# A change to a kernel

A Trainium2 kernel in raw Bass. Each change is traced through the code before it is run; then its result is given, and at the end why.

## The inputs

From the reference program:

~~~python
D_MODEL = 1024
BATCH = 1
SEQ = 256
DEPTH = 2
CTX_LEN = 256
GRID_W = 64
N_HEADS = 8
QK_NOPE = 64
QK_ROPE = 32
QK_DIM = QK_NOPE + QK_ROPE
V_DIM = 64
Q_LORA = 384
KV_LORA = 256
ROPE_BASE = 10000.0
Q_BLOCK = 128
ATTN_W = N_HEADS * V_DIM
ATTN_SCALE = QK_DIM ** -0.5
POOL_WINDOWS = (2, 4, 8, 16)
POOL_GROUPS = 4
POOL_GC = 128
POOL_W = POOL_GROUPS * POOL_GC
FFT_GROUPS = 4
FFT_GC = 128
FFT_W = FFT_GROUPS * FFT_GC
N_BRANCH = 3
OFF_Q = 0
OFF_KV = OFF_Q + Q_LORA
OFF_KR = OFF_KV + KV_LORA
OFF_POOL = OFF_KR + QK_ROPE
OFF_FFT = OFF_POOL + POOL_W
OFF_GATE = OFF_FFT + FFT_W
IN_COLS = OFF_GATE + N_BRANCH * D_MODEL
D_FF = 2816
N_EXPERTS = 8
TOP_K = 2
D_FF_EXPERT = 2816
N_DENSE = (DEPTH + 1) // 2
N_MOE = DEPTH // 2
EPS = 1e-6
kernel_name = "hybrid_mla_pool_fourier_moe_dit"
_drawn_inputs = setup_inputs
def setup_inputs(seed: int = 0) -> dict:
    key = jax.random.key(seed)
    ks = iter(jax.random.split(key, 40))
    D = D_MODEL
    def nrm(shape, scale):
        return jax.random.normal(next(ks), shape, jnp.float32) * scale
    def gain(shape):
        return 1.0 + nrm(shape, 0.02)
    return {
        'x': nrm((BATCH, SEQ, D), 1.0),
        'c': nrm((BATCH, D), 1.0),
        'ctx': nrm((BATCH, CTX_LEN, D), 1.0),
        'c_ctx': nrm((D,), 1.0),
        'w_mod': nrm((DEPTH, D, 6 * D), 0.5 * D ** -0.5),
        'b_mod': nrm((DEPTH, 6 * D), 0.02),
        'g_norm1': gain((DEPTH, D)),
        'w_in': nrm((DEPTH, D, IN_COLS), D ** -0.5),
        'b_gate': nrm((DEPTH, N_BRANCH * D), 0.02),
        'g_q': gain((DEPTH, Q_LORA)),
        'w_uq': nrm((DEPTH, Q_LORA, N_HEADS, QK_DIM), Q_LORA ** -0.5),
        'g_kv': gain((DEPTH, KV_LORA)),
        'w_ukv': nrm((DEPTH, KV_LORA, N_HEADS, QK_NOPE + V_DIM), KV_LORA ** -0.5),
        'w_pool': nrm((DEPTH, POOL_GROUPS, POOL_GC, POOL_GC), POOL_GC ** -0.5),
        's_pool': 1.0 + nrm((DEPTH, POOL_W), 0.1),
        'w_oa': nrm((DEPTH, ATTN_W, D), ATTN_W ** -0.5),
        'w_ob': nrm((DEPTH, POOL_W, D), POOL_W ** -0.5),
        'w_oc': nrm((DEPTH, FFT_W, D), FFT_W ** -0.5),
        'w_out': nrm((DEPTH, D, D), D ** -0.5),
        'g_norm2': gain((DEPTH, D)),
        'ffn_w1': nrm((N_DENSE, D, D_FF), D ** -0.5),
        'ffn_w3': nrm((N_DENSE, D, D_FF), D ** -0.5),
        'ffn_w2': nrm((N_DENSE, D_FF, D), D_FF ** -0.5),
        'moe_router': nrm((N_MOE, D, N_EXPERTS), D ** -0.5),
        'moe_bias': nrm((N_MOE, N_EXPERTS), 0.01),
        'moe_w1': nrm((N_MOE, N_EXPERTS, D, D_FF_EXPERT), D ** -0.5),
        'moe_w3': nrm((N_MOE, N_EXPERTS, D, D_FF_EXPERT), D ** -0.5),
        'moe_w2': nrm((N_MOE, N_EXPERTS, D_FF_EXPERT, D), D_FF_EXPERT ** -0.5),
        'g_final': gain((D,)),
    }
def setup_inputs(seed=0):
    import zlib
    import numpy as np
    out = dict(_drawn_inputs(seed))
    spreads = {}
    factors = {'ctx': 3.38,
     'g_norm1': 5.706,
     'b_gate': 8.0,
     'g_q': 8.0,
     'g_kv': 8.0,
     'g_norm2': 3.626,
     'moe_bias': 3.604,
     'g_final': 2.732}
    for name, (base, spread) in spreads.items():
        noise = np.random.default_rng([zlib.crc32(name.encode()), seed]).standard_normal(out[name].shape)
        drawn = base * np.exp(spread * noise) if base else spread * noise
        out[name] = __import__('jax').numpy.asarray(drawn.astype(out[name].dtype))
    for name, factor in factors.items():
        out[name] = (out[name] * factor).astype(out[name].dtype)
    return out
~~~

## The kernel

This version passes the check below. Parts that the changes do not touch are left out, as marked.

~~~python
import concourse.bass as bass
from concourse import mybir
from concourse.alu_op_type import AluOpType as ALU
ACT = mybir.ActivationFunctionType
F32 = mybir.dt.float32
F32R = mybir.dt.float32r
I32 = mybir.dt.int32
U32 = mybir.dt.uint32
AX = mybir.AxisListType.X
P = 128
D = 1024
KD = D // P
SEQ = 256
T = 2 * SEQ
DEPTH = 2
HEADS = 8
NOPE = 64
ROPE = 32
# ... lines 19 to 23 left out
KKV = KV_LORA // P
# ... lines 25 to 33 left out
EXPERTS = 8
EPS = 1e-6
MODS = 6 * KD
SPLIT_BLOCKS = 16
# ... lines 38 to 42 left out
DENSE_SPLIT = 2
TILES = ["kv0", "kv1", "kr", "q0", "q1", "q2"] + [f"fft{g}" for g in range(GROUPS)] + [f"pool{g}" for g in range(GROUPS)]
NT = len(TILES)
# ... lines 46 to 52 left out
CHUNKS = FF // CW
# ... lines 54 to 57 left out
LINE = 512
# ... lines 59 to 62 left out
def split_stream():
    tiles = []
    for layer in range(DEPTH):
        tiles += [(("in", layer, j), KD) for j in range(NT)]
        tiles += [(("gate", layer, m), KD) for m in range(KD * BRANCHES)]
        tiles += [(("out", layer, j), KD) for j in range(KD)]
        if layer == 0:
            for half, ks in enumerate(DOWN):
                tiles += [((name, i), KD) for i in ks for name in ("upg", "upu")]
                tiles += [(("down", half, j), len(ks)) for j in range(KD)]
    return tiles
TOGETHER = [(("in", layer, 0), ("in", layer, 1)) for layer in range(DEPTH)] + [(("upg", 0), ("upu", 0))]
class Walk:
    def __init__(self):
        self.first, self.step, at, ends = {}, {}, 0, set()
        for key, n in split_stream():
# ... lines 79 to 81 left out
            self.first[key], self.step[key] = start, step
            at += n
            last = start + step * (n - 1)
            ends.add(last)
            self.first[key + ("end",)] = last
        self.blocks = at
        self.units = at // SPLIT_BLOCKS
        assert at % SPLIT_BLOCKS == 0
        ends |= {SPLIT_BLOCKS * (u + 1) - 1 for u in range(self.units)}
        self.marks = sorted(ends)
        self.number = {b: n + 1 for n, b in enumerate(self.marks)}
    def block(self, key, k):
        return self.first[key] + self.step[key] * k
    def tile(self, *key):
        return self.number[self.first[key + ("end",)]]
    def unit(self, u):
# ... lines 98 to 124 stand in the diff
    out = []
    for layer in range(DEPTH):
        out += [("pool", layer), ("v", layer), ("head", layer, 0)]
# ... lines 128 to 134 left out
FIRST_LAYER = {
    "in_evac": NT - 1, "kr": 6, "zeros": 2, "lsq": KKV + KQ, "lss": KKV + KQ, "lvar": 2, "lstd": 2, "lrstd": 2, "lnorm": KKV + KQ,
# ... lines 137 to 159 left out
def load_order(walk, direct_at):
    out, seen = [], set()
    def add(item):
# ... lines 163 to 168 left out
    for layer in range(DEPTH):
# ... lines 170 to 173 left out
        for key in [("pool", layer), ("v", layer), ("head", layer, 0)]:
# ... lines 175 to 186 left out
                    tile("upu", i)
                for j in range(KD):
                    tile("down", half, j)
    assert len(out) == walk.units + len(direct_at)
    return out
def build(nc, A):
# ... lines 193 to 196 left out
    end = nc.sbuf_usable_end
    class Region:
        def __init__(self, at):
            self.at = at
        def line(self):
            self.at = -(-self.at // LINE) * LINE
        def take(self, name, shape, dtype=F32):
            size = 4
            for n in shape[1:]:
                size *= n
            if size >= LINE:
                self.line()
            t = nc.alloc_sbuf_tensor_at(name, shape, dtype, offset=self.at)
            self.at = -(-(self.at + size) // 32) * 32
            assert self.at <= end, (name, self.at - end)
            return t
    fixed = Region(base)
    xT = fixed.take("xT", [P, KD, T])
    y_rows = Region(base).take("y_rows", [P, KD, T], F32R)
    ones = fixed.take("ones", [P, P])
    ident = fixed.take("ident", [P, P])
    iota = fixed.take("iota", [P, P])
    before = fixed.take("before", [P, P])
    cond_in = fixed.take("cond_in", [P, KD, 2])
    cond_t = fixed.take("cond_t", [P, KD, 2])
    cond = fixed.take("cond", [P, KD, 2])
    mod = fixed.take("mod", [P, DEPTH, 2, MODS])
    b_mod = fixed.take("b_mod", [P, DEPTH, MODS])
    gains = fixed.take("gains", [P, 2 * DEPTH + 1, KD])
    coef = fixed.take("coef", [P, 2 * DEPTH, 2, KD])
    b_gate = fixed.take("b_gate", [P, DEPTH, BRANCHES * KD])
    half_b = fixed.take("half_b", [P, DEPTH, BRANCHES * KD])
    s_pool = fixed.take("s_pool", [P, DEPTH, GROUPS])
    g_q = fixed.take("g_q", [P, DEPTH, KQ])
    g_kv = fixed.take("g_kv", [P, DEPTH, KKV])
# ... lines 232 to 235 left out
    fixed.line()
    phase = fixed.at
    dense = Region(phase)
# ... lines 239 to 244 stand in the diff
    gw = dense.take("gw", [P, 2, D])
    crow = dense.take("crow", [P, 2, D])
    aside = Region(gw_at)
# ... lines 248 to 251 left out
    assert aside.at == dense.at
    rope = dense.take("rope", [P, T])
    tables_at = dense.at
    dft_c = dense.take("dft_c", [P, 2 * P])
    dft_l = dense.take("dft_l", [P, 2, 2, SEQ])
    inv_n = dense.take("inv_n", [P, GROUPS, SEQ])
    on_tables = Region(tables_at)
    gate = on_tables.take("gate", [P, T])
    gm = on_tables.take("gm", [P, T])
    on_tables.line()
# ... lines 262 to 268 stand in the diff
    free = dense.at
    mixer = Region(free)
    br_at = mixer.at
    br = mixer.take("br", [P, BRANCHES, KB, T])
    fg = Region(free + KB * T * 4).take("fg", [P, 2, 2 * SEQ])
# ... lines 274 to 277 left out
    early = Region(mixer.at)
    pf = mixer.take("pf", [P, GROUPS, T])
    pool_in_at = mixer.at + 96
# ... lines 281 to 283 left out
    v_b = early.take("v_b", [P, 2, HEADS * VD])
    ym_lo = Region(early.at).take("ym_lo", [P, KD, T], F32R)
    yacc = early.take("yacc", [P, KD, T])
    ym_hi = Region(free + KB * T * 4).take("ym_hi", [P, KD, T], F32R)
    nr = Region(free)
    var = nr.take("var", [P, T // P])
    std = nr.take("std", [P, T // P])
    rstd = nr.take("rstd", [P, T // P])
    diag = nr.take("diag", [P, T // P, P])
    nt = nr.take("nt", [P, 2, T])
    hf = nr.take("hf", [P, KD, SEQ])
    sq_between = Region(h_lo_at).take("sq_between", [P, 3, T])
    sq_fin = Region(phase).take("sq_fin", [P, KD, SEQ])
# ... lines 297 to 310 stand in the diff
    ff = Region(free)
    u_hi = ff.take("u_hi", [P, USLOTS, T], F32R)
    u_lo = ff.take("u_lo", [P, USLOTS, T], F32R)
    ft = ff.take("ft", [P, 2, T])
    fu = ff.take("fu", [P, 2, T])
    ex = Region(phase)
# ... lines 317 to 323 left out
    htok = Region(max(ex.at, nr.at))
    htok_hi = htok.take("htok_hi", [P, 2, D], F32R)
# ... lines 326 to 340 left out
    xg_lo = htok.take("xg_lo", [P, 2, KD, SLOTS], F32R)
    w_slot = htok.take("w_slot", [P, 2])
    xrow = htok.take("xrow", [P, D])
# ... lines 344 to 350 stand in the diff
    }
    junk["out"], junk["down"] = junk["gate"], junk["upu"]
    ps = [nc.alloc_psum_tensor(f"ps{b}", [P, 512], F32) for b in range(8)]
# ... lines 354 to 357 left out
    def S(name):
        if name not in sems:
            sems[name] = nc.alloc_semaphore(name)
        return sems[name]
# ... lines 362 to 376 left out
    def items(layer):
        tiles = range(4) if layer == 0 else (2, 3)
# ... lines 379 to 390 left out
    norms = [("n1_0", 0), ("n2_0", 0), ("n1_1", 0), ("n2_1", SEQ), ("fin", SEQ)]
# ... lines 392 to 395 left out
    def bank(tag):
        return ps[0 if tag == "fin" else 6]
    def one_of(t, e, n):
        return t[:, n:n + 1] if isinstance(e, int) else t[:, bass.ds(e + n, 1)]
# ... lines 400 to 419 stand in the diff
            (rope, A["rope"]), (dft_c, A["dft_c"]), (dft_l, A["dft_l"]), (inv_n, A["inv_n"]),
            (router, A["router"]), (r_bias, A["r_bias"]), (iota, A["iota"]), (before, A["before"]),
        ]
        assert len(small) == EARLY_CONSTS and len(tables) == TABLES
        def load_small(t, a):
# ... lines 425 to 445 stand in the diff
                sp.wait_ge(s, v)
            sp.dma_start(dw[:, n % DIRECT, :, :], A["direct"][n]).then_inc(S(f"direct_in{n % DIRECT}"), 16)
        def load_split(u):
            if u >= DENSE_STAGE:
                sp.wait_ge(S("lo_done"), u - DENSE_STAGE + 1)
            sp.dma_start(stage[:, u % DENSE_STAGE, :], A["split"][u]).then_inc(S(f"split_in{u % DENSE_STAGE}"), 16)
        for at, (kind, n) in enumerate(load_order(walk, direct_at)):
            if at == 3:
                for t, a in tables:
                    load_small(t, a).then_inc(S("tables"), 16)
            if kind == "s" and n == walk.first[("in", 1, 0)] // SPLIT_BLOCKS:
                sp.wait_ge(S("y_hi"), KD)
                for t, a in tables[1:4]:
                    load_small(t, a).then_inc(S("tables_again"), 16)
# ... lines 460 to 463 left out
        def experts(p):
            def load(v0, w, at):
                sp.wait_ge(S("e_lo_done"), passed("e_lo_done", p) + v0 + (w + 1))
                sp.dma_start(estage[:, w % STAGE, :], at).then_inc(S(f"e_in{w % STAGE}"), 16)
# ... lines 468 to 472 left out
        sp.wait_ge(S("most_ready"), 1)
# ... lines 474 to 476 left out
        for name, count, k in (("out_d", 2, 2), ("out_a", 2, 0), ("out_d", 4, 6), ("out_a", 4, 4)):
            sp.wait_ge(S(name), count)
            sp.dma_start(A["out"][:, k:k + 2, :], o_fin[:, k:k + 2, :]).then_inc(S("out_written"), 16)
        sp.wait_ge(S("out_written"), 16 * 4)
    @block.scalar
    def _(act):
        split_at = [0]
        def split_hi(upto):
            while split_at[0] < min(upto, walk.units):
                u = split_at[0]
                act.wait_ge(S(f"split_in{u % DENSE_STAGE}"), 16 * (u // DENSE_STAGE + 1))
                if u >= DENSE_SPLIT:
                    act.wait_ge(S("walked"), walk.unit(u - DENSE_SPLIT))
                act.activation(whi[:, u % DENSE_SPLIT, :, :], stage[:, u % DENSE_STAGE, :].rearrange("p (b c) -> p b c", c=P), ACT.Copy)\
                    .then_inc(S("hi_done"), 1)
# ... lines 492 to 509 stand in the diff
            n = T - first
            act.wait_ge(S("norm_var"), nth(tag) + 1)
            act.activation(std[:, 0:n // P], var[:, 0:n // P], ACT.Sqrt).then_inc(S("norm_std"), 1)
        def norm(tag, first):
            n = T - first
            if tag != "n1_0":
                root(tag, first)
            if tag == "fin":
                for n, k in enumerate((0, 1, 4, 5)):
                    act.wait_ge(S("fin_nt"), n // 2 + 1)
                    act.activation(o_fin[:, k, :], nt[:, n // 2, n % 2 * SEQ:n % 2 * SEQ + SEQ], ACT.Copy,
                                   scale=gains[:, 2 * DEPTH, k:k + 1]).then_inc(S("out_a"), 1)
# ... lines 522 to 526 left out
            def hi(k):
                act.wait_ge(S("norm_hf"), 2 * KD * nth(tag) + len(parts) * (k + 1))
                act.activation(h_hi[:, k, first:T], hslot(k, n), ACT.Copy).then_inc(S("norm_hhi"), 1)
            act.wait_ge(S("norm_coef"), 2 * nth(tag) + 2)
            for k in range(KD):
                act.wait_ge(S("norm_nt"), KD * nth(tag) + k + 1)
                if k >= slots:
                    act.wait_ge(S("norm_hlo"), KD * nth(tag) + k - slots + 1)
# ... lines 535 to 540 left out
            hi(KD - 1)
        act.wait_ge(S("cond_in"), 16)
        act.activation(cond_t[:, :, :], cond_in[:, :, :], ACT.Tanh, scale=0.5).then_inc(S("cond_t"), 1)
# ... lines 544 to 550 stand in the diff
                for k in range(KD):
                    square("n1_0", 0, k)
# ... lines 553 to 561 stand in the diff
                if name == "kr":
                    continue
                a = tile_c0(layer, j)
# ... lines 565 to 568 left out
                elif name.startswith("q"):
                    dst = pq[:, int(name[1]), a:T]
                elif name.startswith("fft"):
# ... lines 572 to 577 left out
                act.activation(dst, src, ACT.Copy).then_inc(S("in_evac"), 1)
                if name == "q2":
                    for i in range(KKV + KQ):
# ... lines 581 to 585 left out
                        rows = pkv[:, i, :] if i < KKV else pq[:, i - KKV, s0:T]
                        act.activation(lsq[:, i % 2, s0:T], rows, ACT.Square).then_inc(S("lsq"), 1)
# ... lines 588 to 592 left out
            for n in range(GROUPS * len(streams(layer))):
# ... lines 594 to 596 left out
                act.activation(fg[:, n % 2, :], ps[2 + n % 2][:, :], ACT.Copy).then_inc(S("fg"), 1)
# ... lines 598 to 601 left out
            def query_rows(h):
                act.wait_ge(S("qk_full"), qk_full(layer, "q", h))
                at = head_at(h)[0]
                act.activation(qT[at:at + NOPE, h % 2, lc:T], ps[7][at:at + NOPE, 0:T - lc], ACT.Copy).then_inc(S("qk_rows"), 1)
            def key_rows(h):
# ... lines 607 to 610 left out
                act.activation(kT[at:at + NOPE, h % 2, :], ps[7][at:at + NOPE, :], ACT.Copy).then_inc(S("qk_rows"), 1)
            for t in range(T // P):
# ... lines 613 to 615 left out
                act.activation(v_rows(t), ps[2 + t % 2][:, :], ACT.Copy).then_inc(S("v_sb"), 1)
            todo = items(layer)
            per = len(todo) // HEADS
            def exps(n):
                _, _, keys = todo[n]
# ... lines 621 to 626 left out
            def probs_t(n):
                _, _, keys = todo[n]
# ... lines 629 to 631 left out
                act.activation(pT[:, n % 2, 0:keys], ps[4 + n % 2][:, 0:keys], ACT.Copy).then_inc(S("pT"), 1)
# ... lines 633 to 660 left out
            def merged_hi(j):
                act.wait_ge(S("y_add"), earlier("y_add", layer) + KD + j + 1)
                act.activation(ym_hi[:, j, lc:T], yacc[:, j, lc:T], ACT.Copy, scale=0.5).then_inc(S("y_hi"), 1)
# ... lines 664 to 674 left out
            if layer == 0:
                def hidden_hi(i):
                    act.wait_ge(S("fu"), i + 1)
                    if i >= USLOTS:
                        act.wait_ge(S("walked"), walk.tile("down", 0, KD - 1))
                    act.activation(u_hi[:, i % USLOTS, :], fu[:, i % 2, :], ACT.Copy).then_inc(S("u_hi"), 1)
                for half, ks in enumerate(DOWN):
                    for i in ks:
                        split_hi(walk.units_up_to("upu", i) + 1)
                        act.wait_ge(S("walked"), walk.tile("upg", i))
                        if i == 0:
                            act.wait_ge(S("norm_hlo"), KD * nth("n2_0") + KD)
# ... lines 687 to 695 left out
        for n in range(8):
            act.wait_ge(S("ht_full"), n + 1)
            dst = (htok_hi, htok_lo)[n // 4]
            act.activation(dst[:, n // 2 % 2, n % 2 * 512:n % 2 * 512 + 512], ps[n % 2][:, :], ACT.Copy).then_inc(S("htok"), 1)
# ... lines 700 to 702 left out
        def experts(p):
            used = S("e_used")
            def hi(v0, w):
                act.wait_ge(S(f"e_in{w % STAGE}"), passed("e_in", p) + v0 * 16 + 16 * (w // STAGE + 1))
                act.wait_ge(used, passed("e_used", p) + v0 * STAGE + (w + 1))
                act.activation(ehi[:, w % SPLIT, :], estage[:, w % STAGE, :], ACT.Copy).then_inc(S("e_hi_done"), 1)
            def gathered_rows(e, x):
                for f in range(2):
                    act.wait_ge(S("ga_full"), passed("ga_full", p) + e * 2 + (2 * x + f + 1))
                    act.activation(xrow[:, f * 512:f * 512 + 512], ps[5 + f][:, :], ACT.Copy).then_inc(S("xrow"), 1)
# ... lines 713 to 717 left out
            def turned_select(e, x):
                act.wait_ge(S("st_full"), passed("st_full", p) + e + (x + 1))
                act.activation(selT[:, x % 2, :], ps[7][:, 0:SEQ], ACT.Copy).then_inc(S("selT"), 1)
                act.activation(w_slot[:, x % 2:x % 2 + 1], ps[7][:, SEQ:SEQ + 1], ACT.Copy).then_inc(S("w_slot"), 1)
# ... lines 722 to 786 left out
    def _(dve):
        split_at = [0]
        def split_lo(upto):
            while split_at[0] < min(upto, walk.units):
                u = split_at[0]
                dve.wait_ge(S("hi_done"), u + 1)
                dve.tensor_tensor(wlo[:, u % DENSE_SPLIT, :, :], stage[:, u % DENSE_STAGE, :].rearrange("p (b c) -> p b c", c=P),
                                  whi[:, u % DENSE_SPLIT, :, :], ALU.subtract).then_inc(S("lo_done"), 1)
                split_at[0] += 1
        def inverse_root(tag, first):
            n = T - first
            dve.wait_ge(S("norm_ss"), summed(tag))
            dve.tensor_scalar(var[:, 0:n // P], bank(tag)[:, 0:n // P], 1.0 / D, EPS, ALU.mult, ALU.add).then_inc(S("norm_var"), 1)
            dve.wait_ge(S("norm_std"), 1 * nth(tag) + 1)
            dve.reciprocal(rstd[:, 0:n // P], std[:, 0:n // P]).then_inc(S("norm_rstd"), 1)
            dve.wait_ge(S("norm_rstd"), 1 * nth(tag) + 1)
# ... lines 803 to 805 left out
        def add_square(tag, first, k):
            n = T - first
            dve.wait_ge(S("norm_sq"), KD * nth(tag) + k + 1)
            if k >= 2:
                dve.wait_ge(S("norm_add"), added(tag, k - 1))
            sq = squares(tag)
            dve.tensor_tensor(sq[:, 0, 0:n], sq[:, 0, 0:n], sq[:, square_slot(tag, k), 0:n], ALU.add).then_inc(S("norm_add"), 1)
        def norm(tag, first):
# ... lines 814 to 816 left out
            dve.wait_ge(S("norm_all"), nth(tag) + 1)
# ... lines 818 to 825 left out
            def lo(k):
                dve.wait_ge(S("norm_hhi"), KD * nth(tag) + k + 1)
# ... lines 828 to 830 left out
            for k in range(KD):
                if k >= 2:
                    dve.wait_ge(S("norm_hf"), 2 * KD * nth(tag) + parts * (k - 1))
                dve.tensor_tensor(nt[:, k % 2, 0:n], xT[:, k, first:T], ps[6][:, 0:n], ALU.mult).then_inc(S("norm_nt"), 1)
# ... lines 835 to 847 left out
        def turned_mods():
            rows = ps[7][:, 0:2 * EARLY_MODS].rearrange("p (j s) -> p j s", s=2)
            for s in (0, 1):
                dve.tensor_tensor(mod[:, 0, s, 0:EARLY_MODS], rows[:, :, s], b_mod[:, 0, 0:EARLY_MODS], ALU.add).then_inc(S("mods"), 1)
        def mods(layer, first, last):
            dve.wait_ge(S("mod_unit"), unit[0])
            for s in (0, 1):
                upto = min(last, 2 * KD) if layer == 1 and s == 0 else last
                dve.tensor_tensor(mod[:, layer, s, first:upto], mod[:, layer, s, first:upto], b_mod[:, layer, first:upto],
                                  ALU.add).then_inc(S("mods"), 1)
        unit = [0]
        def cond_rows(times):
            dve.wait_ge(S("crow_t"), times)
            dve.scalar_tensor_tensor(crow[:, :, :], crow[:, :, :], 1.0, gw[:, :, :], ALU.add, ALU.mult).then_inc(S("crow"), 1)
            dve.wait_ge(S("crow"), times)
# ... lines 863 to 876 stand in the diff
                for s in mod_streams(layer, j):
                    dst = rows if s == 1 else junk[key[0]][:, :]
                    ins = dve.scalar_tensor_tensor(dst, rows, 0.5, crow[:, s, :], ALU.mult, ALU.mult,
                                                   accum_out=mod[:, layer, s, j:j + 1])
                ins.then_inc(S("mod_unit"), 1)
                unit[0] += 1
        dve.wait_ge(S("cond_t"), 1)
        dve.scalar_tensor_tensor(cond[:, :, :], cond_t[:, :, :], 1.0, cond_in[:, :, :], ALU.add, ALU.mult)\
            .then_inc(S("cond"), 1)
# ... lines 886 to 906 stand in the diff
                    dve.wait_ge(S("walked"), walk.tile("in", layer, j))
                    dve.wait_ge(S("tables"), 16 * TABLES)
# ... lines 909 to 911 left out
                    for to, slot in ((64, 0), (0, 1)):
                        dve.wait_ge(S("kr"), earlier("kr", layer) + (2 if to else 4))
                        dve.tensor_tensor(kT[to:to + ROPE, slot, :], kT[to:to + ROPE, 0, :], kT[to:to + ROPE, 1, :], ALU.add)\
                            .then_inc(S("kr"), 1)
                if name == "fft1":
                    for i, width in enumerate((KV_LORA, Q_LORA)):
                        s0 = (0, lc)[i]
                        dve.wait_ge(S("lss"), earlier("lss", layer) + (KKV, KKV + KQ)[i])
                        dve.tensor_scalar(lstd[:, i, s0:T], ps[(6, 2)[i]][:, s0:T], 1.0 / width, EPS, ALU.mult, ALU.add)\
                            .then_inc(S("lvar"), 1)
                if name == "fft2":
# ... lines 923 to 927 left out
                    for i in range(KKV + KQ):
                        s0 = 0 if i < KKV else lc
                        rows = pkv[:, i, :] if i < KKV else pq[:, i - KKV, s0:T]
# ... lines 931 to 960 left out
            def row_max(n):
                _, _, keys = todo[n]
                dve.wait_ge(S("s_full"), earlier("s_full", layer) + n + 1)
                dve.tensor_reduce(stat[:, 0, n % 4:n % 4 + 1], ps[2 + n % 2][:, 0:keys], AX, ALU.max).then_inc(S("max"), 1)
# ... lines 965 to 967 left out
            def normalise(n):
                _, _, keys = todo[n]
# ... lines 970 to 974 left out
            def head_out(h):
# ... lines 976 to 979 left out
                rows = br[at:at + 64, 0, h // 2, lc:T].rearrange("p (a x t) -> p a x t", x=2, t=P)
                for x in range(2):
                    dve.tensor_copy(rows[:, :, x, :], ps[6][64 * x:64 * x + 64, lc // 2:SEQ].rearrange("p (a t) -> p a t", t=P)).then_inc(S("br_a"), 1)
# ... lines 983 to 1034 left out
            for j in range(KD):
                split_lo(walk.units_up_to("out", layer, j) + 1)
                if j >= 2:
                    add_square(f"n2_{layer}", lc, j - 1)
                dve.wait_ge(S("walked"), walk.tile("out", layer, j))
                for s in streams(layer):
                    at = s * SEQ
                    ins = dve.scalar_tensor_tensor(xT[:, j, at:at + SEQ], ps[4 + j % 2][:, at - lc:at - lc + SEQ],
                                                   mod[:, layer, s, 2 * KD + j:2 * KD + j + 1],
# ... lines 1044 to 1052 stand in the diff
                    dve.sem_inc(S("e_lo_done"), STAGE)
            norm(f"n2_{layer}", lc)
            if layer == 0:
                for half, ks in enumerate(DOWN):
                    for i in ks:
                        split_lo(walk.units_up_to("upu", i) + 1)
                        dve.wait_ge(S("ft"), i + 1)
                        dve.wait_ge(S("walked"), walk.tile("upu", i))
                        if i >= 2:
                            dve.wait_ge(S("u_hi"), i - 1)
                        dve.tensor_tensor(fu[:, i % 2, :], ft[:, i % 2, :], ps[2 + i % 2][:, :], ALU.mult).then_inc(S("fu"), 1)
                        split_lo(walk.units_up_to("upu", i) + 2)
                        dve.wait_ge(S("u_hi"), i + 1)
# ... lines 1066 to 1072 stand in the diff
                        if half == 1 and j >= 2:
                            add_square("n1_1", 0, j - 1)
                        dve.wait_ge(S("walked"), walk.tile("down", half, j))
                        if half == 1:
                            dve.wait_ge(S("x_ffn"), j + 1)
                        for s in (0, 1):
                            at = s * SEQ
                            ins = dve.scalar_tensor_tensor(xT[:, j, at:at + SEQ], ps[4 + j % 2][:, at:at + SEQ],
                                                           mod[:, 0, s, 5 * KD + j:5 * KD + j + 1],
                                                           xT[:, j, at:at + SEQ], ALU.mult, ALU.add)
# ... lines 1083 to 1089 stand in the diff
        def step(ins):
            chain[0] += 1
            ins.then_inc(S("rt_step"), 1)
            dve.wait_ge(S("rt_step"), chain[0])
        dve.wait_ge(S("lg_full"), 1)
        for t in range(2):
            step(dve.tensor_tensor(rt_logit[:, t, :], ps[(7, 3)[t]][:, 0:EXPERTS], r_bias[:, :], ALU.add))
# ... lines 1097 to 1102 left out
            dve.tensor_tensor(mask[:, t, :], rt_one[:, t, 0, :], rt_one[:, t, 1, :], ALU.add).then_inc(S("mask"), 1)
# ... lines 1104 to 1120 left out
        def experts(p):
# ... lines 1122 to 1146 left out
            def add_rows(e, x, k4):
                dve.wait_ge(S("sc_full"), passed("sc_full", p) + e * 4 + (4 * x + k4 + 1))
                for i in range(2):
                    kk = 2 * k4 + i
                    dve.scalar_tensor_tensor(xT[:, kk, SEQ:T], ps[5 + k4 % 2][:, i * SEQ:(i + 1) * SEQ],
                                             mod[:, 1, 1, 5 * KD + kk:5 * KD + kk + 1], xT[:, kk, SEQ:T],
                                             ALU.mult, ALU.add).then_inc(S("x_add"), 1)
# ... lines 1154 to 1196 left out
        def last_adds(tag):
            for k4 in range(KD // 2):
                dve.wait_ge(S(f"{tag}_sc"), k4 + 1)
                for i in range(2):
                    kk = 2 * k4 + i
                    dve.scalar_tensor_tensor(xT[:, kk, SEQ:T], ps[5 + k4 % 2][:, i * SEQ:(i + 1) * SEQ],
                                             mod[:, 1, 1, 5 * KD + kk:5 * KD + kk + 1], xT[:, kk, SEQ:T],
                                             ALU.mult, ALU.add).then_inc(S(f"{tag}_add"), 1)
# ... lines 1205 to 1212 left out
        norm("fin", SEQ)
    @block.gpsimd
    def _(pool):
# ... lines 1216 to 1229 stand in the diff
            pool.memset(pool_in[:, :, :, :], 0.0).then_inc(S("pads"), 1)
            n = [0]
            def step(ins):
# ... lines 1233 to 1238 left out
            for g in range(GROUPS):
                pool.wait_ge(S("in_evac"), earlier("in_evac", layer) + 5 + GROUPS + g + 1)
                rows = pool_in[:, g, s0:2, :]
                src = rows
                for a in range(g + 1):
# ... lines 1244 to 1246 left out
                    step(pool.tensor_tensor(dst[:, :, start:PW], src[:, :, start:PW], src[:, :, start - reach:PW - reach], ALU.add))
# ... lines 1248 to 1254 left out
                pool.tensor_tensor(mixed[:, 0, g, lc:T].rearrange("p (s t) -> p s t", t=SEQ), dst, rows[:, :, PAD:PAD + SEQ], ALU.subtract)\
                    .then_inc(S("mixed"), 1)
                pool.wait_ge(S("mixed"), earlier("mixed", layer) + g + 1)
            if layer == 0:
# ... lines 1259 to 1265 stand in the diff
        def block_passes(out, key, k, rhs_hi, rhs_lo, first, last):
            b = at[0]
            assert walk.block(key, k) == b
            u, i = divmod(b, SPLIT_BLOCKS)
            if i == 0:
                pe.wait_ge(S("lo_done"), u + 1)
            hi, lo = whi[:, u % DENSE_SPLIT, i, :], wlo[:, u % DENSE_SPLIT, i, :]
# ... lines 1273 to 1279 left out
        def direct_unit(key):
            n = direct_at[key]
            pe.wait_ge(S(f"direct_in{n % DIRECT}"), 16 * (n // DIRECT + 1))
# ... lines 1283 to 1296 stand in the diff
            for t in range(tiles):
# ... lines 1298 to 1307 stand in the diff
            pe.wait_ge(S("norm_sq"), KD * nth(tag) + KD)
            sum_squares(tag, first, KD - 1, False, True).then_inc(S("norm_ss"), 1)
        def everywhere(tag, first):
# ... lines 1311 to 1324 stand in the diff
                a = tile_c0(layer, j)
                if j >= 2:
                    if TILES[j - 2] == "kr":
# ... lines 1328 to 1330 left out
                for k in range(KD):
                    if j == 0:
                        pe.wait_ge(S("norm_hlo"), KD * nth(f"n1_{layer}") + k + 1)
# ... lines 1334 to 1378 left out
                    pe.wait_ge(S("br_b"), earlier("br_b", layer) + g - 1)
                pe.matmul(ps[4 + g % 2][:, 0:T - lc], dw[:, slot, g, :], mixed[:, 0, g, lc:T], start=True, stop=True)\
                    .then_inc(S("pool_full"), 1)
# ... lines 1382 to 1388 stand in the diff
                    else:
                        pe.wait_ge(S("qk_rows"), qk_rows(layer, "q", h - 1))
# ... lines 1391 to 1414 left out
            def scores(n):
                h, q, keys = todo_a[n]
                rows = head_at(h)[2]
# ... lines 1418 to 1429 left out
            def turn(n):
                _, _, keys = todo_a[n]
# ... lines 1432 to 1452 left out
            def gate_half(m, half):
                if half == 0:
                    if m == 0:
                        pe.wait_ge(S("in_evac"), earlier("in_evac", layer) + NT - 1)
# ... lines 1457 to 1504 left out
            if layer == 0:
                for half, ks in enumerate(DOWN):
                    for i in ks:
# ... lines 1508 to 1514 left out
                        for w, k in order:
                            if i == 0:
                                pe.wait_ge(S("norm_hlo"), KD * nth("n2_0") + k + 1)
                            block_passes(ps[2 * w + i % 2][:, :], (("upg", "upu")[w], i), k, h_hi[:, k, :], h_lo[:, k, :], k == 0, k == KD - 1)
                    for j in range(KD):
                        if half == 0 and j < 2:
                            pe.wait_ge(S("x_mix"), KD)
                        else:
                            pe.wait_ge(S("x_ffn"), KD * half + j - 1)
# ... lines 1524 to 1529 left out
        for k in range(KD):
            pe.wait_ge(S("norm_hf"), 2 * KD * nth("n2_1") + k + 1)
# ... lines 1532 to 1545 left out
        pe.wait_ge(S("norm_hhi"), KD * nth("n2_1") + KD)
# ... lines 1547 to 1552 left out
        pe.matmul(ps[7][:, 48:56], ones[:, :], mask[:, 1, :], start=False, stop=True).then_inc(S("cnt_full"), 1)
        pe.wait_ge(S("norm_hlo"), KD * nth("n2_1") + KD)
# ... lines 1555 to 1557 left out
        def experts(p):
# ... lines 1559 to 1610 left out
            def down(c_, pc, c, v0, w):
# ... lines 1612 to 1691 left out
        def last_squares(k):
            pe.wait_ge(S("norm_sq"), KD * nth("fin") + k + 1)
            ins = sum_squares("fin", SEQ, k, k == 0, k == KD - 1)
            if k == KD - 1:
                ins.then_inc(S("norm_ss"), 1)
# ... lines 1697 to 1709 left out
def _constants():
    import numpy as np
    t = np.arange(SEQ)
    half = ROPE // 2
# ... lines 1714 to 1735 left out
    out = {
        "ones": np.ones((P, P)), "ident": np.eye(P), "iota": np.tile(np.arange(P), (P, 1)),
# ... lines 1738 to 1740 left out
def layout(i):
# ... lines 1742 to 1757 left out
        at = {"kv": off_kv, "q": 0, "fft": off_fft, "pool": off_pool}[name[:-1]] + g * P
        return w[:, at:at + P]
    split = []
    for key, _ in split_stream():
# ... lines 1762 to 1770 left out
        elif kind in ("upg", "upu"):
# ... lines 1772 to 1783 left out
    for key in direct_stream():
        kind, layer = key[0], key[1]
# ... lines 1786 to 1807 left out
    early = [i["w_mod"][0][:, g * GC:(g + 1) * GC].reshape(GROUP_UNITS, 2, P, GC).transpose(0, 2, 1, 3) for g in range(EARLY_GROUPS)]
# ... lines 1809 to 1812 left out
    down = i["moe_w2"][0].reshape(EXPERTS, CHUNKS, 2, P, D).transpose(0, 1, 3, 2, 4).reshape(EXPERTS * CHUNKS, P, 2 * D)
    moe = np.zeros((MOE_UNITS, P, 2 * D), np.float32)
    at = np.arange(EXPERTS * CHUNKS)
# ... lines 1816 to 1819 left out
    gains = np.concatenate([np.stack([i["g_norm1"], i["g_norm2"]], axis=1).reshape(2 * DEPTH, D), i["g_final"][None]], axis=0)
# ... lines 1821 to 1843 left out
~~~

## The check

Each version is built for the chip and then run in the instruction-level simulator with its race detector on. The run must end, and the outputs must be finite and agree with the reference within bounds. A version can fail by a data race, a semaphore race, a deadlock, NaN or inf, wrong values, a read of memory that it has not written, or a refusal by the build. The simulator fills memory that was never written with NaN and refuses most reads of bytes that still belong to an earlier tile.

## Change 1, to the kernel above

~~~diff
--- before.py
+++ after.py
@@ -98,27 +98,26 @@
         return self.number[SPLIT_BLOCKS * (u + 1) - 1]
     def units_up_to(self, *key):
         return self.first[key + ("end",)] // SPLIT_BLOCKS + 1
-EARLY_MODS = KD
+EARLY_MODS = 2 * KD
 GC = 512
 GT = GC // P
 GROUP_UNITS = KD // 2
 EARLY_GROUPS = EARLY_MODS // GT
 EARLY_UNITS = EARLY_GROUPS * GROUP_UNITS
-START_UNITS = KD
+TILE_W = 32
 MOD_TILES = [(0, j) for j in range(EARLY_MODS, MODS)] + [(1, j) for j in range(MODS)]
 def mod_streams(layer, j):
     return (1,) if layer == 1 and j >= 2 * KD else (0, 1)
 def mod_plan():
-    plan = {("start", 0): START_UNITS // 2, ("start", 1): START_UNITS // 2}
-    plan |= {("in", 0, j): n for j, n in enumerate((1, 1, 1, 1, 1, 1, 0, 0, 0, 0, 1, 0, 1, 0))}
+    plan = {("in", 0, j): n for j, n in enumerate((1, 1, 1, 1, 1, 1, 0, 0, 0, 0, 1, 0, 1, 0))}
     plan |= {("gate", 0, m): 1 + m % 2 for m in range(BESIDE, NM)}
     plan |= {("out", 0, j): 1 for j in range(4)}
     plan |= {("upu", i): 3 if 12 <= i < 18 else 2 for i in range(NF) if i != 4}
     plan |= {("down", 0, j): 1 for j in range(KD)}
     return plan
-MOD_FLUSH = [("start", 1), ("in", 0, NT - 1), ("out", 0, KD - 2), ("upu", 4), ("down", 1, 3)]
+MOD_FLUSH = [("in", 0, NT - 1), ("out", 0, KD - 2), ("upu", 4), ("down", 1, 3)]
 def flush_units(n):
-    tiles = [("start", 0), ("start", 1)] + [key for key, _ in split_stream()]
+    tiles = [key for key, _ in split_stream()]
     upto = tiles.index(MOD_FLUSH[n])
     return sum(mod_plan().get(key, 0) for key in tiles[:upto + 1])
 def direct_stream():
@@ -239,6 +238,7 @@
     stage = dense.take("stage", [P, DENSE_STAGE, SPLIT_BLOCKS * P])
     whi = dense.take("whi", [P, DENSE_SPLIT, SPLIT_BLOCKS, P], F32R)
     wlo = dense.take("wlo", [P, DENSE_SPLIT, SPLIT_BLOCKS, P], F32R)
+    wlo_last = dense.at - SPLIT_BLOCKS * P * 4
     dw_at = dense.at
     dw = dense.take("dw", [P, DIRECT, DIRECT_BLOCKS, P])
     gw_at = dense.at
@@ -262,7 +262,7 @@
     rt_at = on_tables.at
     rt = on_tables.take("rt", [P, T])
     assert on_tables.at <= dense.at
-    mw_a = Region(dense.at).take("mw_a", [P, EARLY_UNITS, 2, GC])
+    mw_a = Region(dense.at).take("mw_a", [P, EARLY_UNITS // 2, 2, GC])
     h_hi = dense.take("h_hi", [P, KD, T], F32R)
     h_lo_at = dense.at
     h_lo = dense.take("h_lo", [P, KD, T], F32R)
@@ -297,14 +297,14 @@
     def squares(tag):
         return {"n1_0": sq_ends, "fin": sq_fin}.get(tag, sq_between)
     def square_slot(tag, k):
-        if tag == "n1_0":
-            return k % 2
         if tag == "fin":
             return k
         return 0 if k == 0 else 1 + (k - 1) % 2
-    mw_b = Region(nr.at).take("mw_b", [P, START_UNITS, D])
-    m_rows = Region(end // LINE * LINE - 2 * T * 4 - EARLY_GROUPS * GC * 4).take("m_rows", [2, EARLY_GROUPS * GC])
-    sq_ends = Region(end // LINE * LINE - 2 * T * 4).take("sq_ends", [P, 2, T])
+    mw_b = Region(nr.at).take("mw_b", [P, EARLY_UNITS // 2, 2, GC])
+    m_rows = Region(end // LINE * LINE - EARLY_GROUPS * GC * 4).take("m_rows", [P, EARLY_GROUPS * GC])
+    sq_ends = Region(wlo_last).take("sq_ends", [P, 3, T])
+    cond_32 = Region(wlo_last + 3 * T * 4).take("cond_32", [P, KD, TILE_W])
+    pick = Region(wlo_last + 3 * T * 4 + KD * TILE_W * 4).take("pick", [P, 2])
     lr = Region(free)
     lsq = lr.take("lsq", [P, 2, T])
     lstd = lr.take("lstd", [P, 2, T])
@@ -344,7 +344,6 @@
     nr.line()
     o_fin = nc.alloc_sbuf_tensor_at("o_fin", [P, KD, SEQ], F32, offset=nr.at)
     junk = {
-        "start": Region(pool_in_at).take("junk_start", [P, D]),
         "in": Region(br_at + 2 * KB * T * 4).take("junk_in", [P, D]),
         "gate": Region(rt_at).take("junk_gate", [P, D]),
         "upu": Region(dw_at).take("junk_ffn", [P, D]),
@@ -400,20 +399,21 @@
     def nth(tag):
         return [t for t, _ in norms].index(tag)
     def summed(tag):
-        return KD + nth(tag)
+        return 1 + nth(tag)
     def added(tag, k):
-        return (KD - 2) * (nth(tag) - 1) + k
-    EARLY_CONSTS = 8
+        return (KD - 2) * nth(tag) + k
+    EARLY_CONSTS = 6
     TABLES = 8
-    FLUSH_TILES = [EARLY_MODS + flush_units(i) for i in range(4)]
+    FLUSH_TILES = [EARLY_MODS] + [EARLY_MODS + flush_units(i) for i in range(3)]
     assert FLUSH_TILES[0] >= 2 * KD and FLUSH_TILES[1] >= 3 * KD and FLUSH_TILES[2] >= 5 * KD and FLUSH_TILES[3] == MODS
-    assert EARLY_MODS + flush_units(4) == DEPTH * MODS
+    assert EARLY_MODS + flush_units(3) == DEPTH * MODS
     ctx_block = nc.Block()
     block = ctx_block.__enter__()
     @block.sync
     def _(sp):
+        of_norm = [(ones, A["ones"]), (ident, A["ident"])]
         small = [
-            (ones, A["ones"]), (ident, A["ident"]), (b_mod, A["b_mod"]), (gains, A["gains"]),
+            (b_mod, A["b_mod"]), (gains, A["gains"]),
             (b_gate, A["b_gate"]), (s_pool, A["s_pool"]), (g_q, A["g_q"]), (g_kv, A["g_kv"]),
         ]
         tables = [
@@ -425,21 +425,18 @@
             full = tuple(slice(None) for _ in t.shape)
             return sp.dma_start(t[full], a)
         load_small(cond_in, A["cond"]).then_inc(S("cond_in"), 16)
+        for k in range(0, KD, 2):
+            sp.dma_start(xT[:, k:k + 2, :], A["x"][:, k:k + 2, :]).then_inc(S(f"x_in{k // 4}"), 16)
+        for t, a in of_norm:
+            load_small(t, a).then_inc(S("ones_in"), 16)
+        def early(u):
+            return (mw_a, mw_b)[u // (EARLY_UNITS // 2)][:, u % (EARLY_UNITS // 2), :, :]
+        for u in range(EARLY_UNITS):
+            sp.dma_start(early(u), A["early"][u]).then_inc(S(f"early_in{u // GROUP_UNITS}"), 16)
+            if u == EARLY_UNITS - GROUP_UNITS - 1:
+                for t, a in small:
+                    load_small(t, a).then_inc(S("consts"), 16)
         sp.dma_start(gw[:, :, :], A["cond_rows"]).then_inc(S("cond_rows1"), 16)
-        load_small(*small[0]).then_inc(S("consts"), 16)
-        def load_early_mods(g):
-            for u in range(GROUP_UNITS * g, GROUP_UNITS * (g + 1)):
-                sp.dma_start(mw_a[:, u, :, :], A["early"][u]).then_inc(S(f"early_in{g}"), 16)
-        def load_start_mods(half):
-            for u in range(START_UNITS // 2 * half, START_UNITS // 2 * (half + 1)):
-                sp.dma_start(mw_b[:, u, :], A["mods"][u]).then_inc(S(f"start_in{half}"), 16)
-        for t, a in small[1:]:
-            load_small(t, a).then_inc(S("consts"), 16)
-        sp.dma_start(xT[:, :, :], A["x"]).then_inc(S("x_in"), 16)
-        load_start_mods(0)
-        load_early_mods(0)
-        load_start_mods(1)
-        load_early_mods(1)
         def load_direct(n):
             if n >= DIRECT:
                 s, v = direct_used(n - DIRECT)
@@ -492,18 +489,15 @@
                 split_at[0] += 1
         def square(tag, first, k):
             if tag == "n1_0":
-                if k == 0:
-                    act.wait_ge(S("x_in"), 16)
+                if k % 4 == 0:
+                    act.wait_ge(S(f"x_in{k // 4}"), 16 * 2)
             elif tag == "fin":
                 act.wait_ge(S("fn_add"), k + 1)
             elif tag == "n1_1":
                 act.wait_ge(S("x_ffn"), KD + k + 1)
             else:
                 act.wait_ge(S("x_mix"), KD * int(tag[3]) + k + 1)
-            if tag == "n1_0":
-                if k >= 2:
-                    act.wait_ge(S("norm_ss"), k - 1)
-            elif k >= 3 and tag != "fin":
+            if k >= 3 and tag != "fin":
                 act.wait_ge(S("norm_add"), added(tag, k - 2))
             act.activation(squares(tag)[:, square_slot(tag, k), 0:T - first], xT[:, k, first:T], ACT.Square).then_inc(S("norm_sq"), 1)
         def root(tag, first):
@@ -544,7 +538,6 @@
         def row_tanh(times):
             act.wait_ge(S(f"cond_rows{times}"), 16)
             act.activation(crow[:, :, :], gw[:, :, :], ACT.Tanh, scale=0.5).then_inc(S("crow_t"), 1)
-        row_tanh(1)
         for layer in range(DEPTH):
             lc = c0(layer)
             if layer == 0:
@@ -553,9 +546,10 @@
                 root("n1_0", 0)
                 for g in range(EARLY_GROUPS):
                     act.wait_ge(S("mod_rows"), g + 1)
-                    act.activation(m_rows[:, g * GC:(g + 1) * GC], ps[2 + g][0:2, :], ACT.Copy).then_inc(S("m_rows"), 1)
-                    if g == EARLY_GROUPS - 2:
-                        split_hi(DENSE_SPLIT)
+                    act.activation(m_rows[:, g * GC:(g + 1) * GC], ps[2 + g][:, :], ACT.Copy).then_inc(S("m_rows"), 1)
+                split_hi(1)
+                row_tanh(1)
+                split_hi(DENSE_SPLIT)
             norm(f"n1_{layer}", 0)
             for j, name in enumerate(TILES):
                 split_hi(walk.units_up_to("in", layer, j) + 1)
@@ -863,14 +857,8 @@
         def mod_units(*key):
             for _ in range(mod_plan().get(key, 0)):
                 u = unit[0]
-                if u < START_UNITS:
-                    if u % (START_UNITS // 2) == 0:
-                        dve.wait_ge(S(f"start_in{u // (START_UNITS // 2)}"), 16 * START_UNITS // 2)
-                    rows = mw_b[:, u, :]
-                else:
-                    at = u - START_UNITS
-                    dve.wait_ge(S(f"mod_in{at % 2}"), 16 * (at // 2 + 1))
-                    rows = gw[:, at % 2, :]
+                dve.wait_ge(S(f"mod_in{u % 2}"), 16 * (u // 2 + 1))
+                rows = gw[:, u % 2, :]
                 layer, j = MOD_TILES[u]
                 if u >= 1 and len(mod_streams(layer, j)) == 2:
                     dve.wait_ge(S("mod_unit"), u)
@@ -886,21 +874,26 @@
         dve.wait_ge(S("cond"), 1)
         dve.tensor_scalar(cond_t[:, :, :], cond[:, :, :], 0.5, None, ALU.mult).then_inc(S("cond"), 1)
         dve.wait_ge(S("cond"), 2)
-        cond_rows(1)
-        mod_units("start", 0)
+        dve.memset(cond_32[:, :, :], 0.0).then_inc(S("cond"), 1)
+        dve.wait_ge(S("cond"), 3)
+        dve.tensor_copy(cond_32[:, :, 0:2], cond_t[:, :, :]).then_inc(S("cond"), 1)
+        dve.wait_ge(S("ones_in"), 16 * 2)
+        dve.tensor_reduce(pick[:, :], ident[:, :].rearrange("p (j q) -> p q j", q=TILE_W)[:, 0:2, :], AX, ALU.add).then_inc(S("cond"), 1)
+        for k in range(1, KD - 1):
+            add_square("n1_0", 0, k)
         inverse_root("n1_0", 0)
-        mod_units("start", 1)
         dve.wait_ge(S("consts"), 16 * EARLY_CONSTS)
         dve.tensor_scalar(half_b[:, :, :], b_gate[:, :, :], 0.5, None, ALU.mult).then_inc(S("half_b"), 1)
-        split_lo(1)
-        mods(0, EARLY_MODS, FLUSH_TILES[0])
         dve.wait_ge(S("mod_turned"), EARLY_GROUPS)
         turned_mods()
-        dve.wait_ge(S("mods"), 4)
+        dve.wait_ge(S("mods"), 2)
         coefs(0, 0)
+        split_lo(1)
         for layer in range(DEPTH):
             lc = c0(layer)
             norm(f"n1_{layer}", 0)
+            if layer == 0:
+                cond_rows(1)
             for j, name in enumerate(TILES):
                 split_lo(walk.units_up_to("in", layer, j) + 1)
                 if name == "kr":
@@ -1044,9 +1037,9 @@
                                                    xT[:, j, at:at + SEQ], ALU.mult, ALU.add)
                 ins.then_inc(S("x_mix"), 1)
                 mod_units("out", layer, j)
-                if ("out", layer, j) == MOD_FLUSH[2]:
+                if ("out", layer, j) == MOD_FLUSH[1]:
                     mods(0, FLUSH_TILES[1], FLUSH_TILES[2])
-                    dve.wait_ge(S("mods"), 8)
+                    dve.wait_ge(S("mods"), 6)
                     coefs(0, 1)
                 if layer == DEPTH - 1 and j == KD - 1:
                     dve.wait_ge(S("lo_done"), walk.units)
@@ -1066,7 +1059,7 @@
                         dve.tensor_tensor(u_lo[:, i % USLOTS, :], fu[:, i % 2, :], u_hi[:, i % USLOTS, :], ALU.subtract)\
                             .then_inc(S("u_lo"), 1)
                         mod_units("upu", i)
-                        if ("upu", i) == MOD_FLUSH[3]:
+                        if ("upu", i) == MOD_FLUSH[2]:
                             mods(0, FLUSH_TILES[2], FLUSH_TILES[3])
                     for j in range(KD):
                         split_lo(walk.units_up_to("down", half, j) + 1)
@@ -1083,7 +1076,7 @@
                         ins.then_inc(S("x_ffn"), 1)
                         mod_units("down", half, j)
                 mods(1, 0, MODS)
-                dve.wait_ge(S("mods"), 12)
+                dve.wait_ge(S("mods"), 10)
                 coefs(1, 0)
                 coefs(1, 1)
         chain = [0]
@@ -1216,14 +1209,14 @@
         def load_mods(first, last):
             for u in range(first, last):
                 if u >= 2:
-                    pool.wait_ge(S("mod_unit"), START_UNITS + u - 1)
-                pool.dma_start(gw[:, u % 2, :], A["mods"][START_UNITS + u]).then_inc(S(f"mod_in{u % 2}"), 16)
-        before_windows = flush_units(1) - START_UNITS
+                    pool.wait_ge(S("mod_unit"), u - 1)
+                pool.dma_start(gw[:, u % 2, :], A["mods"][u]).then_inc(S(f"mod_in{u % 2}"), 16)
+        before_windows = flush_units(0)
         for layer in range(DEPTH):
             s0 = streams(layer)[0]
             lc = c0(layer)
             if layer == 0:
-                pool.wait_ge(S("early_in1"), 16 * GROUP_UNITS)
+                pool.wait_ge(S(f"early_in{EARLY_GROUPS - 1}"), 16 * GROUP_UNITS)
                 pool.wait_ge(S("crow"), 1)
                 load_mods(0, before_windows)
             pool.wait_ge(S("norm_hlo"), KD * nth(f"n1_{layer}") + KD)
@@ -1259,7 +1252,7 @@
                 pool.wait_ge(S("br_a"), 2 * HEADS)
                 pool.dma_start(gw[:, :, :], A["cond_rows"]).then_inc(S("cond_rows2"), 16)
                 pool.wait_ge(S("crow"), 2)
-                load_mods(before_windows, len(MOD_TILES) - START_UNITS)
+                load_mods(before_windows, len(MOD_TILES))
     @block.tensor
     def _(pe):
         at = [0]
@@ -1283,14 +1276,18 @@
             return n % DIRECT
         def early_rows(g):
             pe.wait_ge(S(f"early_in{g}"), 16 * GROUP_UNITS)
-            for k in range(KD):
-                u = GROUP_UNITS * g + k // 2
-                ins = pe.matmul(ps[2 + g][0:2, :], cond_t[:, k, :], mw_a[:, u, k % 2, :], start=(k == 0), stop=(k == KD - 1))
+            quarters = P // TILE_W
+            for i in range(KD // quarters):
+                for q in range(quarters):
+                    k = i * quarters + q
+                    u = GROUP_UNITS * g + k // 2
+                    w = (mw_a, mw_b)[u // (EARLY_UNITS // 2)][:, u % (EARLY_UNITS // 2), k % 2, :]
+                    ins = pe.matmul(ps[2 + g][TILE_W * q:TILE_W * (q + 1), :], cond_32[:, k, :], w, start=(i == 0), stop=(i == KD // quarters - 1))
             ins.then_inc(S("mod_rows"), 1)
         def early_turn(g):
             pe.wait_ge(S("m_rows"), g + 1)
             for j in range(GT * g, GT * (g + 1)):
-                ins = pe.matmul(ps[7][:, 2 * j:2 * j + 2], m_rows[:, j * P:(j + 1) * P], ident[0:2, 0:2], start=True, stop=True)
+                ins = pe.matmul(ps[7][:, 2 * j:2 * j + 2], m_rows[:, j * P:(j + 1) * P], pick[:, :], start=True, stop=True)
             ins.then_inc(S("mod_turned"), 1)
         def sum_squares(tag, first, k, begin, end):
             tiles = (T - first) // P
@@ -1298,10 +1295,6 @@
                 ins = pe.matmul(bank(tag)[:, t:t + 1], squares(tag)[:, square_slot(tag, k), t * P:(t + 1) * P], ones[:, 0:1],
                                 start=(begin and t == 0), stop=(end and t == tiles - 1))
             return ins
-        def first_squares():
-            for k in range(KD):
-                pe.wait_ge(S("norm_sq"), k + 1)
-                sum_squares("n1_0", 0, k, k == 0, k == KD - 1).then_inc(S("norm_ss"), 1)
         def added_squares(tag, first):
             pe.wait_ge(S("norm_add"), added(tag, KD - 2))
             sum_squares(tag, first, 0, True, False)
@@ -1311,14 +1304,15 @@
             pe.wait_ge(S("norm_diag"), nth(tag) + 1)
             pe.matmul(bank(tag)[:, 0:T - first], ones[:, :], diag[:, 0:(T - first) // P, :].rearrange("p t c -> p (t c)"), start=True, stop=True)\
                 .then_inc(S("norm_all"), 1)
-        pe.wait_ge(S("cond"), 2)
-        pe.wait_ge(S("consts"), 16 * EARLY_CONSTS)
-        first_squares()
+        pe.wait_ge(S("cond"), 5)
+        pe.wait_ge(S("ones_in"), 16 * 2)
+        added_squares("n1_0", 0)
         early_rows(0)
-        early_rows(1)
-        early_turn(0)
         everywhere("n1_0", 0)
-        early_turn(1)
+        for g in range(1, EARLY_GROUPS):
+            early_rows(g)
+            early_turn(g - 1)
+        early_turn(EARLY_GROUPS - 1)
         for layer in range(DEPTH):
             lc = c0(layer)
             for j, name in enumerate(TILES):
@@ -1382,7 +1376,7 @@
             def queries(h):
                 slot = direct_unit(("head", layer, h // 2))
                 if h == 0:
-                    pe.wait_ge(S("mods"), 6)
+                    pe.wait_ge(S("mods"), 4)
                 else:
                     if h % 2 == 1:
                         pe.wait_ge(S("qk_rows"), qk_rows(layer, "k", h))
~~~

### Trace

1. The diff by hunk.
- Planning: `EARLY_MODS` 8→16, `START_UNITS` removed, `TILE_W = 32` added, `MOD_FLUSH` loses its first entry.
- Space: `wlo_last` marks the second `wlo` slot. `mw_a` and `mw_b` hold 8 early units each, `m_rows` becomes [P, 2048], and `sq_ends` (3 slots), `cond_32` and `pick` go into `wlo_last`. `junk["start"]` is gone.
- Counts: `summed`, `added`, `EARLY_CONSTS` 6, `FLUSH_TILES`.
- SP: x in four DMAs (`x_in0`, `x_in1`), `ones_in`, `early_in0..3`, consts after unit 11, then `cond_rows1`.
- ACT: square waits, full-partition `m_rows` copies, `row_tanh(1)` moved.
- DVE: `mod_units` loses its start branch; `cond_32` and `pick` are built; `n1_0` adds its squares; `split_lo(1)` and `cond_rows(1)` move; `mods` waits drop by 2.
- Pool: the START offset is removed.
- PE: column-tiled `early_rows`, `early_turn` with `pick`, `added_squares` for `n1_0`, four groups.

2. Plan arithmetic. `EARLY_GROUPS` = 16/4 = 4 and `EARLY_UNITS` = 16. The "in" plan sums to 8, so `FLUSH_TILES` begins [16, 24]. The old values were 8+8 = 16 and 8+16 = 24. Every later entry likewise trades 8 start units for 8 early tiles, so the asserts against `MODS` and 96 hold as before. The host's `early` list follows `EARLY_GROUPS`; the lines making `mods` are left out.

3. Space.
- A `wlo` slot is 16·128·4 = 8192 bytes. `sq_ends` takes 0–6144, `cond_32` 6144–7168 and `pick` 7168–7176. The starts are multiples of 512, so `take` does not shift them.
- `mw_a` is 8·4096 = 32768 bytes, as before (8 units). `mw_b` was 8·1024·4 = 32768 and is the same now.
- `m_rows` starts at end−8192, the old start (4096+4096). Together the old `m_rows` and `sq_ends` spanned the same bytes, so the footprint has not grown.

4. Could `split_lo` overwrite the aliases while they are read? Slot 1 is written for u=1. The call `split_lo(1)` touches only slot 0. The first printed call that can reach u=1 is `split_lo(walk.units_up_to("in", layer, j) + 1)` with j=0. DVE has by then passed `dve.wait_ge(S("mod_turned"), EARLY_GROUPS)`, which the last PE turn increments. PE's reads of `sq_ends`, `cond_32` and `pick` all precede that increment in its queue, and the Trainium skill's TensorE page has matmuls complete in program order. ACT's last square is covered because PE waited for `norm_sq` = 8. Any hidden `split_lo` inside `norm` would also come after. No overlap in time.

5. `cond` chain. Increments: cond 1, cond_t 2, memset 3, copy 4, reduce 5. The copy over the zeroed bytes waits for 3, and PE waits for 5, which needs all five. `ident` is guarded by `ones_in` ≥ 32, the full count of its two DMAs.

6. The tiled matmul. For g=0, i=0, q=0..3 use k=0..3 with start, writing partitions 0–31, 32–63, 64–95 and 96–127 of `ps[2]`; i=1 uses k=4..7 and adds. Does the start of q=1 clear q=0's bits? The Trainium skill's PSUM page makes the zero region one bank times the 32-partition quadrants written, so the four groups are independent. Operands are [128,32] and [128,512] fp32, and the output starts are legal column tiles. All 128 partitions of the bank are written, so the wider ACT copy reads no unwritten bytes.

7. The turn. `pick[p,q]` = Σ_j ident[p, 32j+q], which is 1 where p mod 32 = q, for q = 0, 1. Multiplying sums the four quarters' rows for each stream; the other 30 rows are zeros. Columns 2j for j=0..15 reach 32 in `ps[7]`, and `turned_mods` reads 2·16 columns. Repeated starts clear bits but leave finished data. The sum over k is complete.

8. Squares. ACT writes k=0→slot 0, 1→1, 2→2, 3→1, …, 7→1. The k=3 write waits for `norm_add` ≥ 1, so slot 1 has been added; k=7 waits for 5, and slot 1's k=5 has been added. DVE adds k=1..6: k=2 waits for `norm_add` ≥ 1, k=6 for 5. PE waits for 6, sums slot 0, then waits for `norm_sq` 8 and sums slot 1. The norm now makes six increments, so n2_0's base is 6·1, matching `added`. `norm_ss` gets one increment per norm: `summed` is 1, and for fin 5.

9. x loads. k=0,2 go to `x_in0` and k=4,6 to `x_in1`; ACT waits for 32 at k=0 and at k=4. DVE reaches xT only after PE's `norm_ss`, which follows all the squares. Both counts are complete totals, so a partial one cannot pass.

10. Consts. The split from 8 to 2+6 matches the list. DVE waits for 16·6 before `half_b`, `turned_mods` and `coefs`. PE's printed early reads need only `ones` besides `pick`; `ident` is read into `pick` after `ones_in`. ACT reaches the norm's inputs through `norm_coef`.

11. Is there a cycle? ACT: squares, root (needs `norm_var`), four row copies, `split_hi(1)`, tanh, `split_hi(2)`, norm. PE: squares, rows 0, `everywhere` (needs `norm_diag`), then rows and turns alternating. DVE: adds, `inverse_root` (needs PE's squares and ACT's root), `mod_turned`, coefs, `split_lo(1)` (needs ACT's `hi_done`). ACT's copy 0 needs only PE rows 0. SP's first split loads have no wait, since `u >= DENSE_STAGE` is false. The chain moves forward only.

12. gw and Pool. ACT and DVE read gw before `crow` = 1, for which Pool waits. Pool loads u=0,1, then u=2 waits for `mod_unit` ≥ 1, and u=7 for 6. DVE has used six units by j=5, and u=6 at j=10 needs only `mod_unit` ≥ 5 at Pool. `mod_in{u % 2}` counts start at zero as before. This pacing holds.

13. `mods` counts: 2 turned, 4 after the in flush (its lines are left out; PE's wait drops 6→4), 6 out, 8 upu, 10 layer 1. The waits read 2, 4, 6, 10. Consistent.

14. Early buffers being reused. h_hi and h_lo cover `mw_a`, and junk "in" (free+16384) falls in `mw_b`. ACT writes h_hi after `norm_coef`, DVE writes junk after `mod_turned`, and both follow PE's last early read. Banks 2–5 are reused only after PE itself waited for all four `m_rows`; bank 7's DVE read precedes `norm_hlo`.

15. Weighing. No fault was found. The riskiest access is the scratch laid in `wlo`'s last slot, closed by `dve.wait_ge(S("mod_turned"), EARLY_GROUPS)`; next are the interleaved quadrant groups in one bank, closed by the quadrant-wise zero region. The left-out users of the renumbered semaphores are the remaining uncertainty. The forecast is that the version passes.

Verdict before the run: it passes the check (chance of passing: 87 in 100).

### Result

The version passed the check.

## Why change 1 passed

A near version failed with a data race:

~~~text
RaceCondition: Single-core race (core 0)
WRITE(mw_b_111) without proper synchronization with prior op WRITE(sq_ends_113) which is DVE instruction #8, but this WRITE is only synchronized with DVE instructions through #0. The current op is SDMA packets on HWDGE queue of SP (qSPDynamicHW) engines 0,1,2,3,4,5,6,7,8,9,10,11,12,13,14,15 (#28 on engine 0).
Prior Instruction I-4757 : DVE TensorTensor wait:S[norm_add]>=2 out=[dt.float32@sq_ends_113_set:[[1536, 128], [1, 512]]] in=[dt.float32@sq_ends_113_set:[[1536, 128], [1, 512]], dt.float32@sq_ends_113_set+512:[[1536, 128], [1, 512]]] op=AluOpType.add  update:S[norm_add]++1
[cut]
~~~

From that version to this one:

~~~diff
--- before.py
+++ after.py
@@ -239,4 +239,5 @@
     whi = dense.take("whi", [P, DENSE_SPLIT, SPLIT_BLOCKS, P], F32R)
     wlo = dense.take("wlo", [P, DENSE_SPLIT, SPLIT_BLOCKS, P], F32R)
+    wlo_last = dense.at - SPLIT_BLOCKS * P * 4
     dw_at = dense.at
     dw = dense.take("dw", [P, DIRECT, DIRECT_BLOCKS, P])
@@ -302,7 +303,7 @@
     mw_b = Region(nr.at).take("mw_b", [P, EARLY_UNITS // 2, 2, GC])
     m_rows = Region(end // LINE * LINE - EARLY_GROUPS * GC * 4).take("m_rows", [P, EARLY_GROUPS * GC])
-    sq_ends = Region(end // LINE * LINE - EARLY_GROUPS * GC * 4 - 3 * T * 4).take("sq_ends", [P, 3, T])
-    cond_32 = Region(rt_at).take("cond_32", [P, KD, TILE_W])
-    pick = Region(rt_at + KD * TILE_W * 4).take("pick", [P, 2])
+    sq_ends = Region(wlo_last).take("sq_ends", [P, 3, T])
+    cond_32 = Region(wlo_last + 3 * T * 4).take("cond_32", [P, KD, TILE_W])
+    pick = Region(wlo_last + 3 * T * 4 + KD * TILE_W * 4).take("pick", [P, 2])
     lr = Region(free)
     lsq = lr.take("lsq", [P, 2, T])
~~~

The easiest place to break it is the home of `sq_ends`. SP issues `sp.dma_start(early(u), A["early"][u])` with no wait, so bytes under `mw_a` or `mw_b` may be written while the squares are being added.

The near version put `sq_ends` directly below `m_rows`, from end−14336 to end−8192 with the end rounded down to a line. The message shows SP's write of `mw_b_111` unordered with DVE's write of `sq_ends_113`. That TensorTensor waits for `norm_add` ≥ 2 and reads slot 1, so it is the add of k=3. The scratch therefore overlapped the tail of `mw_b`.

`sq_ends = Region(wlo_last).take("sq_ends", [P, 3, T])` removes the overlap: in the printed code the tensor `wlo` is written only by DVE's `split_lo`, and none of the early DMAs targets its bytes. Slot 1 is first needed for u=1, after `dve.wait_ge(S("mod_turned"), EARLY_GROUPS)`, and by then PE has read `sq_ends`, `cond_32` and `pick`. The `split_lo(1)` before the loop fills slot 0 only.

The deciding rule, from the message, is that writes to the same bytes by a DMA and by an engine's instruction need synchronization. `cond_32` and `pick` moved off `rt_at` in the same edit; no run shows whether they raced there.

On a chip. No chip run of this version is shown, and a pass in the simulator leaves that open.

The trace in hindsight. The forecast was right. Step 4 decided it: the second `wlo` slot is next written after `mod_turned`, when every reader of the scratch has finished. Step 3 supports it: `m_rows` starts at end−8192, as before, and `mw_b` keeps 32768 bytes. The trace never asked what an unwaited early DMA could overwrite, which is the fault the near run shows. Step 14's "(free+16384)" rests on `KB`, whose value is left out; step 13's count of 4 rests on left-out lines, as it says. The pass settles, for the simulator, the doubt about left-out users of the renumbered semaphores.

To carry over. When scratch grows in space shared with buffers that DMAs fill without a wait, add up the bytes against each such buffer, or place it where the only later writer is ordered after its last reader.
